# A change to a kernel

A Trainium2 kernel in raw Bass. Each change is traced through the code before it is run; then its result is given, and at the end why.

## The inputs

From the reference program:

~~~python
D_MODEL = 1024
BATCH = 1
SEQ = 512
DEPTH = 1
CONV_CH = D_MODEL
CONV_WIDTH = 31
N_HEADS = 16
HEAD_DIM = 64
ATTN_DIM = N_HEADS * HEAD_DIM
DILATION_GROUPS = ((128, 1), (512, 4), (2048, 16))
ATTN_BLOCK = 128
D_FF = 2816
FFN_CONV_WIDTH = 3
EPS = 1e-6
SPLITS = (2 * CONV_CH, 2 * CONV_CH + ATTN_DIM, 2 * CONV_CH + 2 * ATTN_DIM, 2 * CONV_CH + 3 * ATTN_DIM)
IN_COLS = 2 * CONV_CH + 3 * ATTN_DIM + 2 * D_MODEL
DEPTH_2 = 2
CHUNK = 64
Q_BLOCK = 128
N_MIXERS = 3
HEAD_DIM_2 = D_MODEL // N_HEADS
INNER = N_HEADS * HEAD_DIM_2
IDX_HEADS = 8
IDX_DIM = 64
TOPK_MAX = 256
DIFF_HEADS = N_HEADS // 2
DIFF_DIM = HEAD_DIM_2
ROPE_THETA = 10000.0
LN_EPS = 1e-5
RMS_EPS = 1e-5
ALPHA = (2.0 * DEPTH_2) ** 0.25
BETA = (8.0 * DEPTH_2) ** -0.25
A_IN = 4 * INNER + IDX_HEADS * IDX_DIM + IDX_HEADS + IDX_DIM
B_IN = 4 * INNER
C_IN = 4 * INNER
_drawn_inputs = setup_inputs
def setup_inputs(seed=0):
    out = dict(first_inputs(seed))
    for name, value in second_inputs(seed + 1).items():
        if name != "x":
            out[name + "_2"] = value
    return out
def setup_inputs(seed=0):
    import zlib
    import numpy as np
    out = dict(_drawn_inputs(seed))
    spreads = {}
    factors = {'gate_b': 8.0, 'conv_b': 3.847, 'q_norm_g': 3.914, 'k_norm_g': 3.407, 'ffn_conv_b': 3.867}
    for name, (base, spread) in spreads.items():
        noise = np.random.default_rng([zlib.crc32(name.encode()), seed]).standard_normal(out[name].shape)
        drawn = base * np.exp(spread * noise) if base else spread * noise
        out[name] = __import__('jax').numpy.asarray(drawn.astype(out[name].dtype))
    for name, factor in factors.items():
        out[name] = (out[name] * factor).astype(out[name].dtype)
    return out
~~~

## The kernel

This version passes the check below. Parts that the changes do not touch are left out, as marked.

~~~python
from contextlib import ExitStack
import concourse.bass as bass
import numpy as np
from concourse import mybir
F32 = mybir.dt.float32
F32R = mybir.dt.float32r
ALU = mybir.AluOpType
ACT = mybir.ActivationFunctionType
AX = mybir.AxisListType
P = 128
SEQ = 512
TT = SEQ // P
D = 1024
KT = D // P
HEADS = 16
HD = 64
# ... lines 17 to 19 left out
FT = FF // P
FCW = 3
IH = 8
# ... lines 23 to 25 left out
LN_EPS = 1e-5
ALPHA = 4.0 ** 0.25
SLAB = KT * P
SLOTS = 4
BIG = 1e30
MARK = -3e38
CREDIT = 8
# ... lines 33 to 40 left out
SLAB0, _n = {}, 0
for _name, _count in PHASES:
    SLAB0[_name] = _n
# ... lines 44 to 51 left out
TILE0, _n = {}, 8
for _name, _count in TILES:
    TILE0[_name] = _n
    _n += _count
PHASE_SLABS = dict(PHASES)
X0, X_TURNS, X_FREE = {}, {}, {}
# ... lines 58 to 60 left out
    X0[_name], X_TURNS[_name] = _hi, _turn
    X_FREE[_name] = SLAB_END[_after] if _after else 0
# ... lines 63 to 99 left out
def program(nc, x, wstream, consts, small, lnv, out):
    with ExitStack() as ctx:
# ... lines 102 to 104 left out
        def sem(name):
            if name not in sems:
                sems[name] = ctx.enter_context(nc.semaphore(name))
            return sems[name]
        PSUM = ctx.enter_context(nc.psum_tensor("PSUM", [P, 8, SEQ], F32))
        W_HI = fixed("W_HI", [P, SLOTS, SLAB], F32R)
        W_LO = fixed("W_LO", [P, SLOTS, SLAB], F32R)
        X_HI = fixed("X_HI", [P, KT, SEQ], F32R)
        X_LO = fixed("X_LO", [P, KT, SEQ], F32R)
        GATE_A = fixed("GATE_A", [P, KT, SEQ])
        GATE_B = fixed("GATE_B", [P, KT, SEQ])
# ... lines 116 to 121 left out
        row_ms = fixed("row_sums", [P, 2 * TT])
        qscale = fixed("qscale", [P, 1])
        X_SCALED = GATE_B[:, :, :].rearrange("p k s -> p (k s)").rearrange("p (t d) -> p t d", t=TT)
        RESIDUAL = GATE_B[:, :, :].rearrange("p k s -> p (k s)").rearrange("p (t d) -> p t d", t=TT)
        X_TOKENS = GATE_A[:, :, :].rearrange("p k s -> p (k s)").rearrange("p (t d) -> p t d", t=TT)
# ... lines 127 to 129 left out
        with nc.sbuf_tensor("O_HI", [P, TT, D], F32R) as O_HI:
            with nc.sbuf_tensor("O_LO", [P, TT, D], F32R) as O_LO:
# ... lines 132 to 137 left out
        with nc.sbuf_tensor("CONV_IN", [P, KT, SEQ + CW - 1], F32) as CONV_IN:
            pass
        CONV_LO = conv.enter_context(nc.sbuf_tensor("CONV_LO", [P, KT, SEQ], F32R))
        conv.enter_context(nc.sbuf_tensor("pad", [P, KT, CW - 1], F32))
# ... lines 142 to 146 left out
        CONV_SQ = CONV_IN[:, :, 0:SEQ]
        conv.close()
        att = scope.enter_context(ExitStack())
        def attention_buffer(name, shape, dt=F32):
            return att.enter_context(nc.sbuf_tensor(name, shape, dt))
        QK_HI = attention_buffer("QK_HI", [P, 2, 2, SEQ], F32R)
        QK_LO = attention_buffer("QK_LO", [P, 2, 2, SEQ], F32R)
        V_HI = attention_buffer("V_HI", [P, TT, 2, P], F32R)
        V_LO = attention_buffer("V_LO", [P, TT, 2, P], F32R)
        PROBS = attention_buffer("PROBS", [P, 2, 10 * P])
        PT_HI = attention_buffer("PT_HI", [P, 2, PT_BLOCKS, P], F32R)
        PT_LO = attention_buffer("PT_LO", [P, 2, PT_BLOCKS, P], F32R)
        soft_stats = attention_buffer("soft_stats", [P, 3, TT, 2])
        INVERSE = attention_buffer("INVERSE", [P, SEQ])
# ... lines 161 to 163 left out
        def index_buffer(name, shape, dt=F32):
            return ix.enter_context(nc.sbuf_tensor(name, shape, dt))
        INDEX_Q = index_buffer("INDEX_Q", [P, TT, SEQ])
        INDEX_KW = index_buffer("INDEX_KW", [P, TT, IH + HD])
        INDEX_KW_T = index_buffer("INDEX_KW_T", [P, SEQ])
        INDEX_K = index_buffer("INDEX_K", [P, TT, P])
# ... lines 170 to 178 left out
        def stick_buffer(name, shape, dt=F32):
            return stick.enter_context(nc.sbuf_tensor(name, shape, dt))
        STICK_QK_HI = stick_buffer("STICK_QK_HI", [P, 2, 2, SEQ], F32R)
        STICK_QK_LO = stick_buffer("STICK_QK_LO", [P, 2, 2, SEQ], F32R)
        STICK_V_HI = stick_buffer("STICK_V_HI", [P, TT, P], F32R)
        STICK_V_LO = stick_buffer("STICK_V_LO", [P, TT, P], F32R)
        STICK_LOGS = stick_buffer("STICK_LOGS", [P, 2, TRI_W + P])
        STICK_HI = stick_buffer("STICK_HI", [P, 2, TRI_W], F32R)
        STICK_LO = stick_buffer("STICK_LO", [P, 2, TRI_W], F32R)
        TRIANGLES = stick_buffer("TRIANGLES", [P, 4, P], F32R)
        NORM_GAINS = stick_buffer("NORM_GAINS", [P, 2, D])
        norm_stats = stick_buffer("norm_stats", [P, TT, 2, 6])
        mean_var = stick_buffer("mean_var", [P, TT, 2])
# ... lines 192 to 194 left out
        FFN_HI = ffn.enter_context(nc.sbuf_tensor("FFN_HI", [P, FT, SEQ], F32R))
        FFN_LO = ffn.enter_context(nc.sbuf_tensor("FFN_LO", [P, FT, SEQ], F32R))
# ... lines 197 to 212 left out
        def o_part(k):
            return slice(k * P, (k + 1) * P)
# ... lines 215 to 217 left out
        w_neg, slab_done = sem("w_neg"), sem("slab_done")
        tile_free = sem("tile_free")
# ... lines 220 to 223 left out
        ident = cst("ident")
# ... lines 225 to 236 left out
        def pair_turns(eng, pair):
            for i in range(PAIRS):
                pair(i, i % 2, first=i == 0, last=i == PAIRS - 1)
        block = ctx.enter_context(nc.Block())
        @block.sync
        def _(sp):
            for t in range(TT):
                sp.dma_start(X_TOKENS[:, t, :], x[t * P:(t + 1) * P, :]).then_inc(x_in[t], 16)
            sp.dma_start(CONST[:, :], consts).then_inc(const_in, 16)
            sp.dma_start(SMALLS[:, :], small).then_inc(const_in, 16)
# ... lines 247 to 255 stand in the diff
                r = n % SLOTS
                pool.wait_ge(w_hi_in[r], 16 * (n // SLOTS + 1))
                pool.tensor_scalar(W_LO[:, r, :], W_HI[:, r, :].bitcast(F32), -1.0, 0.0, ALU.mult, ALU.add)\
                    .then_inc(w_neg, 1)
                pool.wait_ge(w_neg, n + 1)
                pool.dma_start(W_LO[:, r, :], wstream[n], accum_op=ALU.add).then_inc(w_lo_in[r], 16)
            pool.memset(zero[:, :], 0.0).then_inc(sem("filled"), 1)
            for n in range(SLABS):
                if n >= SLOTS:
# ... lines 265 to 270 left out
        def _(pe):
            def slab_ready(n):
                pe.wait_ge(w_lo_in[n % SLOTS], 16 * (n // SLOTS + 1))
            def mm3(o, lh, ll, rh, rl, start, stop):
                pe.matmul(o, lh, rh, start=start, stop=False)
                pe.matmul(o, lh, rl, start=False, stop=False)
                return pe.matmul(o, ll, rh, start=False, stop=stop)
            def transpose_x(name, src, ready):
                for t in range(TT):
                    pe.wait_ge(*ready(t))
                    for k in range(KT):
# ... lines 282 to 309 stand in the diff
                        k = 2 * n + kk
                        if ready:
                            ready(k)
                        for t in range(TT):
                            a, w = slice(t * P, (t + 1) * P), slice(kk * SEQ, (kk + 1) * SEQ)
# ... lines 315 to 324 stand in the diff
                for i in range(0, turns):
                    for c in range(2):
                        t_half(4 * c, s0 + 8 * i + 4 * c, KT, X_HI, X_LO, t0 + 8 * i + 4 * c - 4)
            def slab_quarter(n, part, s0, bank, free):
                s = (s0 + n) % SLOTS
                if part == 0:
                    slab_ready(s0 + n)
                    pe.wait_ge(tile_free, free)
                for k in range(2 * part, 2 * part + 2):
                    w = slice(k * P, (k + 1) * P)
                    mm = mm3(PSUM[:, bank, :], W_HI[:, s, w], W_LO[:, s, w], X_HI[:, k, :], X_LO[:, k, :],
# ... lines 336 to 338 left out
            def softmax_attention(a, name, table, early):
                s0, t0 = SLAB0[name], TILE0[name]
# ... lines 341 to 343 left out
                def turn_qk(i):
                    for j in range(2):
# ... lines 346 to 348 left out
                        for t in range(TT):
                            mm = pe.transpose(PSUM[:, TURN_BANK[j], t * P:(t + 1) * P], QKV[:, j, t, o_part(i)], ident)
                        mm.then_inc(sem(f"{a}_turned"), 1)
                def scores(i, q):
# ... lines 353 to 356 left out
                    for part in range(3):
                        l, r = (QK_LO if part == 2 else QK_HI), (QK_LO if part == 1 else QK_HI)
                        for h in range(2):
                            d = slice(h * HD, (h + 1) * HD)
                            mm = pe.matmul(PSUM[:, SCORE_BANK[q % 2][h], 0:n], l[d, par, 0, c], r[d, par, 1, 0:n],
                                           start=part == 0, stop=part == 2)
                    mm.then_inc(sem(f"{a}_scores"), 1)
                def turn_p(i, q):
                    after(pe, f"{a}_exp", 8 * i + 2 * q + 2)
                    for h in range(2):
                        bank = TURN_BANK[q if q < 2 else h]
# ... lines 368 to 377 left out
                        for kb in range(q + 1):
                            k = PROB_AT[q] + kb * P
                            mm = pe.transpose(PSUM[:, bank, at + kb * P:at + (kb + 1) * P], PROBS[:, h, k:k + P], ident)
# ... lines 381 to 436 left out
            def stick_attention():
# ... lines 438 to 467 left out
                def values(i, h):
# ... lines 469 to 471 left out
                    for kb in range(TT):
                        w = slice(TRI_AT[kb], TRI_AT[kb] + SEQ - kb * P)
                        mm = mm3(PSUM[:, VALUE_BANK, kb * P:], STICK_V_HI[:, kb, :], STICK_V_LO[:, kb, :], STICK_HI[:, h, w],
                                 STICK_LO[:, h, w], kb == 0, kb == TT - 1)
                    mm.then_inc(sem("c_pv"), 1)
                def pair(i, par, first, last):
                    def quarters(j, a, b):
# ... lines 479 to 482 left out
                        for k in range(2 * a, 2 * b):
                            w = slice(k * P, (k + 1) * P)
                            mm = mm3(PSUM[:, STICK_SLAB_BANK, :], W_HI[:, s, w], W_LO[:, s, w], X_HI[:, k, :], X_LO[:, k, :],
# ... lines 486 to 517 left out
            for k in range(KT):
                pe.wait_ge(sem("conv_sq"), k + 1)
                mm = pe.matmul(PSUM[:, 4, :], cst("ones"), CONV_SQ[:, k, :], start=k == 0, stop=k == KT - 1)
            mm.then_inc(sem("conv_ms"), 1)
            pe.wait_ge(sem("conv_mean"), 1)
            t_half(4, SLAB0["v_tail"], KT, X_HI, X_LO, TILE0["v_tail"])
            f_phase("conv_out", lambda k: pe.wait_ge(sem("conv_lo"), k + 1), lambda k: CONV_HI[:, k, :],
                    lambda k: CONV_LO[:, k, :], upper=4)
# ... lines 526 to 554 stand in the diff
                for t in range(TT):
                    src = INDEX_Q[:, t, k * P:(k + 1) * P] if k < TT else INDEX_K[:, t, :]
                    mm = pe.transpose(PSUM[:, k, t * P:(t + 1) * P], src, ident)
                mm.then_inc(sem("i_turned"), 1)
            give(pe, "i_scores")
            pe.wait_ge(tile_free, TILE0["x_idx"] + 5)
            for u in range(3 * IH):
                qb, h = u // IH + 1, u % IH
                r = slice(h % 2 * HD, h % 2 * HD + HD)
                need(pe, "i_relu", u - 3)
                pe.matmul(PSUM[:, u % 4, 0:(qb + 1) * P], INDEX_Q_T[r, h // 2, qb * P:(qb + 1) * P],
                          INDEX_K_T[r, 0:(qb + 1) * P], start=True, stop=True).then_inc(sem("i_scores"), 1)
# ... lines 567 to 574 stand in the diff
                slab_ready(SLAB0["qk_b"] + j)
                for k in range(KT):
                    w = slice(k * P, (k + 1) * P)
                    ready(k)
                    mm = mm3(PSUM[:, j, :], W_HI[:, s, w], W_LO[:, s, w], X_HI[:, k, :], X_LO[:, k, :],
                             k == 0, k == KT - 1)
                mm.then_inc(slab_done, 1)
            s0 = SLAB0["v_b"]
            t_half(4, s0, KT, X_HI, X_LO, TILE0["qk_b"])
            need(pe, "c_qk_lo", 2)
            t_half(0, s0 + 4, KT, X_HI, X_LO, TILE0["qk_b"])
            give(pe, "c_z", "c_r", "c_pv")
# ... lines 587 to 593 stand in the diff
                act.wait_ge(slab_done, X_FREE[name])
                for k in range(KT):
                    act.wait_ge(sem("x_turned"), X_TURNS[name] + k + 1)
                    act.activation(X_HI[:, k, :], PSUM[:, k, :], ACT.Copy,
                                   scale=scale[:, k:k + 1] if scale is not None else 1.0).then_inc(sem("x_hi"), 1)
            def root_mean_squares(src, scratch, nth, ready):
                for t in range(TT):
                    act.wait_ge(*ready(t))
# ... lines 602 to 605 left out
                        .then_inc(sem("root"), 1)
            def load_root_table():
                act.activation(warm[:, :], zero[:, :], ACT.Sqrt).then_inc(sem("warmed"), 1)
            def copy_tokens(name, j0, turns=None, first_bank=0):
                s0 = SLAB0[name]
                turns = turns or PHASE_SLABS[name] // 8
                for i in range(0, turns):
                    for c in range(2):
                        act.wait_ge(slab_done, s0 + 8 * i + 4 * c + 4)
                        for t in range(TT):
                            dst = QKV[:, bass.ds(i + j0, 1), t, c * SEQ:(c + 1) * SEQ]
                            bank = (first_bank + 4 * c) % 8 + t
                            act.activation(dst, PSUM[:, bank:bank + 1, :], ACT.Copy).then_inc(tile_free, 1)
            def attention(a, sq, sk, name, table, early):
# ... lines 620 to 637 left out
                def pt_hi(i, q, h=None):
# ... lines 639 to 641 left out
                    if h is None:
                        dst, src = pt_block(PT_HI, slice(0, 2), q), \
                            PSUM[:, TURN_BANK[q], 0:2 * n].rearrange("p (h b c) -> p h b c", h=2, c=P)
                    else:
                        dst, src = pt_block(PT_HI, h, q), PSUM[:, TURN_BANK[h], 0:n].rearrange("p (b c) -> p b c", c=P)
# ... lines 647 to 727 left out
                gates(PAIRS, 1)
                out_hi(i)
            def layer_root(nth):
# ... lines 731 to 738 stand in the diff
            act.wait_ge(const_in, 32)
            copy_x("n1", sml("g1"))
            s0 = SLAB0["glu"]
            for i in range(0, 4):
                for m in range(2):
                    tile = bass.ds(2 * i + m, 1)
                    act.wait_ge(slab_done, s0 + 4 * i + 2 * m + 1)
# ... lines 746 to 790 left out
                act.activation(X_HI[:, k, :], GATE_A[:, k, :], ACT.Copy, scale=0.5).then_inc(sem("x_hi"), 1)
            load_root_table()
            root_mean_squares(RESIDUAL, X_TOKENS, 1, lambda t: (tile_free, TILE0["w_out"] + TT + t + 1))
# ... lines 794 to 796 left out
            for i in range(0, FT // 2):
# ... lines 798 to 806 left out
                    need(act, "up_conv", 8 * i + 4 * m + 2)
                    act.activation(FFN_CONV[:, 2 * m, :], FFN_CONV[:, 2 * m, :], ACT.Silu).then_inc(sem("up_silu"), 1)
                for m in range(2):
# ... lines 810 to 826 stand in the diff
                act.activation(dst, PSUM[:, k, :], ACT.Copy).then_inc(tile_free, 1)
            give(act, "i_relu")
            for u in range(3 * IH):
                n = (u // IH + 2) * P
                need(act, "i_scores", u + 1)
                need(act, "i_acc", u - 3)
                act.activation(INDEX_RELU[:, u % 4, 0:n], PSUM[:, u % 4, 0:n], ACT.Relu, scale=HD ** -0.5)\
# ... lines 834 to 840 left out
                act.wait_ge(sem("x_turned"), X_TURNS["n4"] + k + 1)
# ... lines 842 to 877 left out
                act.activation(X_HI[:, k, :], O_T[:, k, :], ACT.Copy).then_inc(sem("x_hi"), 1)
# ... lines 879 to 909 left out
        def _(dve):
            def lo_x(name, scale):
                for k in range(KT):
                    dve.wait_ge(sem("x_hi"), X0[name] + k + 1)
                    dve.scalar_tensor_tensor(X_LO[:, k, :], PSUM[:, k, :],
                                             scale[:, k:k + 1] if scale is not None else 1.0,
                                             X_HI[:, k, :].bitcast(F32), ALU.mult, ALU.subtract)\
                        .then_inc(sem("x_lo"), 1)
# ... lines 918 to 938 stand in the diff
                    for h in range(2):
                        dve.scalar_tensor_tensor(HEAD_BIAS[:, h, :], cst("dist"), cst("slopes")[:, 2 * i + h:2 * i + h + 1],
                                                 cst("nlnw"), ALU.mult, ALU.add).then_inc(sem("a_hb"), 1)
# ... lines 942 to 970 left out
                def pt_lo(i, q, h=None):
# ... lines 972 to 974 left out
                    if h is None:
                        src = PSUM[:, TURN_BANK[q], 0:2 * n].rearrange("p (h b c) -> p h b c", h=2, c=P)
                    else:
                        src = PSUM[:, TURN_BANK[h], 0:n].rearrange("p (b c) -> p b c", c=P)
                    dve.tensor_tensor(pt_block(PT_LO, both, q), src, pt_block(PT_HI, both, q).bitcast(F32),
                                      ALU.subtract).then_inc(sem(f"{a}_pt_lo"), 1)
                def gate(n):
# ... lines 982 to 988 left out
                    else:
                        after(dve, "b_gate", n + 1)
                        bank = OUT_BANK if early and n == 1 else SLAB_BANK
# ... lines 992 to 1062 left out
            def rope(src, heads, cos, sin, n):
# ... lines 1064 to 1072 left out
                    dve.wait_ge(step, 4 * n - 4)
                dve.tensor_tensor(a, v, c, ALU.mult).then_inc(step, 1)
                dve.tensor_tensor(b, v, s, ALU.mult).then_inc(step, 1)
# ... lines 1076 to 1117 stand in the diff
            step = sem("conv_step")
            for i in range(0, KT // 2):
                dve.wait_ge(tile_free, TILE0["glu"] + 4 * i + 4)
                for m in range(2):
                    v, g = CONV_IN[:, bass.ds(2 * i + m, 1), CW - 1:], CONV[:, bass.ds(2 * i + m, 1), :]
                    dve.tensor_tensor(v, v, g, ALU.mult).then_inc(sem("glu_mul"), 1)
                for tap in range(CW):
                    for m in range(2):
                        acc = CONV[:, bass.ds(2 * i + m, 1), :]
                        src = CONV_IN[:, bass.ds(2 * i + m, 1), tap:tap + SEQ]
# ... lines 1128 to 1168 left out
            for j in range(2):
                for t in range(TT):
                    v = QKV[:, j, t, :].rearrange("p (h e) -> p h e", e=HD)
                    dve.tensor_tensor(v, v, dup(head_ms[:, j * TT + t, :], HD), ALU.mult).then_inc(sem("q_normal"), 1)
            dve.wait_ge(sem("q_normal"), 8)
            attention("a", st_q, st_k, lambda q, h: HEAD_BIAS[:, h, (3 - q) * P:], "gates", A_QUARTERS, 0)
            def mix_lo(k):
                dve.wait_ge(sem("x_hi"), X0["mix"] + k + 1)
                dve.scalar_tensor_tensor(X_LO[:, k, :], GATE_A[:, k, :], 0.5, X_HI[:, k, :].bitcast(F32), ALU.mult,
                                         ALU.subtract).then_inc(sem("x_lo"), 1)
            s0 = SLAB0["attn_out"]
# ... lines 1180 to 1186 stand in the diff
                dve.wait_ge(sem("mixed"), k + 1)
                dve.sem_inc(tile_free, 1)
                if k:
# ... lines 1190 to 1197 stand in the diff
                for m in range(2):
                    for v in range(2):
                        b, n = 2 * m + v, 4 * m + 2 * v
# ... lines 1201 to 1211 left out
                for m in range(2):
                    need(dve, "up_silu", 2 * i + m + 1)
                    dve.tensor_tensor(FFN_CONV[:, 2 * m + 1, :], FFN_CONV[:, 2 * m + 1, :], FFN_CONV[:, 2 * m, :], ALU.mult)\
                        .then_inc(sem("u_mul"), 1)
                for m in range(2):
                    need(dve, "u_hi", 2 * i + m + 1)
# ... lines 1218 to 1225 stand in the diff
            for t in range(TT):
                rope(INDEX_Q[:, t, :], IH, trig("cos", t), trig("sin", t), t).then_inc(sem("rope_step"), 1)
            dve.wait_ge(tile_free, TILE0["idx"] + 6)
            for t in range(TT):
                rope(INDEX_KW[:, t, IH:], 1, trig("cos", t), trig("sin", t), TT + t).then_inc(sem("rope_step"), 1)
# ... lines 1231 to 1266 left out
            dve.tensor_scalar(MASK[:, :], MASK[:, :], MARK, BIG, ALU.not_equal, ALU.mult).then_inc(sem("masked"), 1)
            dve.wait_ge(tile_free, TILE0["kv2"] + 8)
# ... lines 1269 to 1271 left out
                        .then_inc(sem("rope_step"), 1)
            dve.wait_ge(sem("rope_step"), 4 * 16)
            dve.wait_ge(sem("masked"), 1)
# ... lines 1275 to 1290 stand in the diff
                                         STICK_QK_HI[:, par, j, :].bitcast(F32), ALU.mult, ALU.subtract)\
                    .then_inc(sem("c_qk_lo"), 1)
                need(dve, "c_qk_lo", 2 * i + j + 1)
# ... lines 1294 to 1342 left out
            def stick_pair(i, par, first, last):
# ... lines 1344 to 1359 left out
                if last:
                    for k in range(3):
                        stick_out_lo(k)
                    split_weights(i, 1)
                    for k in range(3, KT - 1):
                        stick_out_lo(k)
# ... lines 1366 to 1375 stand in the diff
    count = (dist >= 0) * ((dist <= 128) * 1.0 + (dist % 4 == 0) + (dist % 16 == 0))
    valid = count > 0
    c = {
        "ident": np.eye(P), "ones": np.ones((P, P)),
# ... lines 1380 to 1393 left out
def t_slabs(w, n=SEQ):
    kts = w.shape[0] // P
# ... lines 1396 to 1398 left out
def weight_stream(i):
    w_in, wa, wb, up = i["w_in"][0], i["w_in_a_2"][0], i["w_in_b_2"][0], i["w_up"][0]
# ... lines 1401 to 1405 left out
    parts = [
# ... lines 1407 to 1445 left out
~~~

## The check

Each version is built for the chip and then run in the instruction-level simulator with its race detector on. The run must end, and the outputs must be finite and agree with the reference within bounds. A version can fail by a data race, a semaphore race, a deadlock, NaN or inf, wrong values, a read of memory that it has not written, or a refusal by the build. The simulator fills memory that was never written with NaN and refuses most reads of bytes that still belong to an earlier tile.

## Change 1, to the kernel above

~~~diff
--- before.py
+++ after.py
@@ -247,9 +247,12 @@
             sp.wait_ge(tile_free, TILE0["attn_out"] + 8)
             sp.dma_start(RESIDUAL, x.rearrange("(t p) d -> p t d", p=P)).then_inc(sem("res_in"), 16)
             for t in range(TT):
-                sp.wait_ge(sem("normed"), TT + t + 1)
-                sp.dma_start(out[t * P:(t + 1) * P, :], RESIDUAL[:, t, :]).then_inc(sem("stored"), 16)
-            sp.wait_ge(sem("stored"), 16 * TT)
+                parts = 2 if t == TT - 1 else 1
+                for n in range(parts):
+                    c = slice(n * D // parts, (n + 1) * D // parts)
+                    sp.wait_ge(sem("normed"), TT + t + n + 1)
+                    sp.dma_start(out[t * P:(t + 1) * P, c], RESIDUAL[:, t, c]).then_inc(sem("stored"), 16)
+            sp.wait_ge(sem("stored"), 16 * (TT + 1))
         @block.gpsimd
         def _(pool):
             def remainder(n):
@@ -282,28 +285,53 @@
                         mm = pe.transpose(PSUM[:, k, t * P:(t + 1) * P], src[:, t, k * P:(k + 1) * P], ident)
                         if t == TT - 1:
                             mm.then_inc(sem("x_turned"), 1)
+            def turn_scaled(scaled, free):
+                for c in range(2):
+                    if c:
+                        pe.wait_ge(tile_free, free)
+                    for t in range(TT):
+                        if c == 0:
+                            pe.wait_ge(sem("x_scaled"), scaled + t + 1)
+                        for k in range(4 * c, 4 * c + 4):
+                            mm = pe.transpose(PSUM[:, k, t * P:(t + 1) * P], X_TOKENS[:, t, k * P:(k + 1) * P], ident)
+                            if t == TT - 1:
+                                mm.then_inc(sem("x_turned"), 1)
             def x_ready(name, least=0):
                 return lambda k: pe.wait_ge(sem("x_lo"), X0[name] + max(k, least) + 1)
-            def f_phase(name, ready, hi=lambda k: X_HI[:, k, :], lo=lambda k: X_LO[:, k, :], upper=0):
+            def f_phase(name, ready, hi=lambda k: X_HI[:, k, :], lo=lambda k: X_LO[:, k, :], upper=0, wide=False):
                 s0, t0 = SLAB0[name], TILE0[name]
                 def turn(i, first):
                     for j in range(4):
                         s = (s0 + 4 * i + j) % SLOTS
                         slab_ready(s0 + 4 * i + j)
-                        pe.wait_ge(tile_free, t0 - upper if first else t0 + 4 * i + j - 3)
+                        bank = j + 4 * (i % 2) * wide
+                        if wide:
+                            pe.wait_ge(tile_free, t0 + max(0, 4 * i + j - 7))
+                        else:
+                            pe.wait_ge(tile_free, t0 - upper if first else t0 + 4 * i + j - 3)
                         for k in range(KT):
                             w = slice(k * P, (k + 1) * P)
                             if first and j == 0:
                                 ready(k)
-                            mm = mm3(PSUM[:, j, :], W_HI[:, s, w], W_LO[:, s, w], hi(k), lo(k),
+                            mm = mm3(PSUM[:, bank, :], W_HI[:, s, w], W_LO[:, s, w], hi(k), lo(k),
                                      k == 0, k == KT - 1)
                         mm.then_inc(slab_done, 1)
                 turn(0, True)
                 for i in range(1, PHASE_SLABS[name] // 4):
                     turn(i, False)
-            def t_half(bank, s0, kts, hi, lo, free, ready=None):
+            def t_half(bank, s0, kts, hi, lo, free, ready=None, tokens=None, aside=None):
                 pe.wait_ge(tile_free, free)
-                for n in range(kts // 2):
+                def products(n, t):
+                    s = (s0 + n) % SLOTS
+                    for kk in range(2):
+                        k = 2 * n + kk
+                        if ready and t == 0:
+                            ready(k)
+                        a, w = slice(t * P, (t + 1) * P), slice(kk * SEQ, (kk + 1) * SEQ)
+                        lh, ll = (hi[:, t, o_part(k)], lo[:, t, o_part(k)]) if hi is O_HI else (hi[:, k, a], lo[:, k, a])
+                        mm = mm3(PSUM[:, bank + t, :], lh, ll, W_HI[:, s, w], W_LO[:, s, w], k == 0, k == kts - 1)
+                    return mm
+                def slab(n):
                     s = (s0 + n) % SLOTS
                     slab_ready(s0 + n)
                     for kk in range(2):
@@ -315,10 +343,24 @@
                             lh, ll = (hi[:, t, o_part(k)], lo[:, t, o_part(k)]) if hi is O_HI else (hi[:, k, a], lo[:, k, a])
                             mm = mm3(PSUM[:, bank + t, :], lh, ll, W_HI[:, s, w], W_LO[:, s, w], k == 0, k == kts - 1)
                     mm.then_inc(slab_done, 1)
-            def t_phase(name, ready=None, kts=KT, hi=X_HI, lo=X_LO, first_bank=0):
+                for n in range(kts // 2 - (2 if tokens else 0)):
+                    if aside and n == aside[0]:
+                        aside[1]()
+                    slab(n)
+                if tokens:
+                    for t in range(TT):
+                        for n in (kts // 2 - 2, kts // 2 - 1):
+                            if t == 0:
+                                slab_ready(s0 + n)
+                            mm = products(n, t)
+                            if t == TT - 1:
+                                mm.then_inc(slab_done, 1)
+                        if t < TT - 1:
+                            mm.then_inc(sem(tokens), 1)
+            def t_phase(name, ready=None, kts=KT, hi=X_HI, lo=X_LO, first_bank=0, ahead=0, tokens=None, aside=None):
                 s0, t0, n = SLAB0[name], TILE0[name], kts // 2
-                t_half(first_bank, s0, kts, hi, lo, t0 - first_bank, ready)
-                t_half(4 - first_bank, s0 + n, kts, hi, lo, t0)
+                t_half(first_bank, s0, kts, hi, lo, t0 - ahead, ready)
+                t_half(4 - first_bank, s0 + n, kts, hi, lo, t0, tokens=tokens, aside=aside)
             def t_loop(name, turns):
                 s0, t0 = SLAB0[name], TILE0[name]
                 pe.wait_ge(tile_free, t0)
@@ -526,29 +568,37 @@
             pe.wait_ge(tile_free, TILE0["gates"])
             softmax_attention("a", "gates", A_QUARTERS, 0)
             f_phase("attn_out", lambda k: pe.wait_ge(sem("a_ol"), k + 1), lambda k: O_HI[:, :, o_part(k)],
-                    lambda k: O_LO[:, :, o_part(k)])
-            t_phase("w_out", x_ready("mix"), first_bank=4)
-            transpose_x("n2", X_TOKENS, lambda t: (sem("x_scaled"), TT + t + 1))
+                    lambda k: O_LO[:, :, o_part(k)], wide=True)
+            t_phase("w_out", x_ready("mix"), ahead=4, tokens="w_out_token")
+            turn_scaled(TT, TILE0["up"])
             f_phase("up", x_ready("n2"))
-            t_phase("down", lambda k: pe.wait_ge(sem("u_lo"), k + 1 + CREDIT), FT, FFN_HI, FFN_LO, first_bank=4)
-            transpose_x("n3", RESIDUAL, lambda t: (tile_free, TILE0["idx"]))
+            def turn_residual(ks, bank, ready):
+                pe.wait_ge(tile_free, ready)
+                for t in range(TT):
+                    for k in ks:
+                        mm = pe.transpose(PSUM[:, bank + k - ks[0], t * P:(t + 1) * P], RESIDUAL[:, t, k * P:(k + 1) * P], ident)
+                        if t == TT - 1:
+                            mm.then_inc(sem("x_turned"), 1)
+            t_phase("down", lambda k: pe.wait_ge(sem("u_lo"), k + 1 + CREDIT), FT, FFN_HI, FFN_LO, first_bank=4,
+                    tokens="down_token", aside=(4, lambda: turn_residual(range(0, 4), 4, TILE0["down"] + 4)))
             s0, t0 = SLAB0["idx"], TILE0["idx"]
-            t_half(0, s0, KT, X_HI, X_LO, t0, x_ready("n3", 3))
+            t_half(4, s0, KT, X_HI, X_LO, t0 - 4, x_ready("n3", 3),
+                   aside=(1, lambda: turn_residual(range(4, 8), 0, TILE0["down"] + 8)))
             s, n = (s0 + 4) % SLOTS, IH + HD
             slab_ready(s0 + 4)
             for k in range(KT):
                 w = slice(k * n, (k + 1) * n)
-                mm = mm3(PSUM[0:n, 4, :], W_HI[:, s, w], W_LO[:, s, w], X_HI[:, k, :], X_LO[:, k, :],
+                mm = mm3(PSUM[0:n, 0, :], W_HI[:, s, w], W_LO[:, s, w], X_HI[:, k, :], X_LO[:, k, :],
                          k == 0, k == KT - 1)
             mm.then_inc(slab_done, 1)
             s0, t0, i0 = SLAB0["q2"], TILE0["q2"], TILE0["idx"]
-            t_half(0, s0, KT, X_HI, X_LO, i0 + 4)
+            t_half(4, s0, KT, X_HI, X_LO, i0 + 4)
             pe.wait_ge(tile_free, i0 + 5)
             for t in range(TT):
-                mm = pe.transpose(PSUM[:, 5, t * n:(t + 1) * n], INDEX_KW_T[0:n, t * P:(t + 1) * P],
+                mm = pe.transpose(PSUM[:, 1, t * n:(t + 1) * n], INDEX_KW_T[0:n, t * P:(t + 1) * P],
                                   CONST[0:n, C_AT["ident"].start:C_AT["ident"].start + n])
             mm.then_inc(sem("i_kw"), 1)
-            t_half(4, s0 + 4, KT, X_HI, X_LO, t0)
+            t_half(0, s0 + 4, KT, X_HI, X_LO, t0)
             pe.wait_ge(tile_free, TILE0["x_idx"])
             pe.wait_ge(sem("i_roped"), TT + 1)
             for k in range(TT + 1):
@@ -567,8 +617,8 @@
             need(pe, "i_relu", 3 * IH)
             t_loop("kv2", 2)
             softmax_attention("b", "g2", B_QUARTERS, B_EARLY)
-            t_phase("out_a", lambda k: pe.wait_ge(sem("b_ol"), k + 1), hi=O_HI, lo=O_LO)
-            transpose_x("n4", X_TOKENS, lambda t: (sem("x_scaled"), 2 * TT + t + 1))
+            t_phase("out_a", lambda k: pe.wait_ge(sem("b_ol"), k + 1), hi=O_HI, lo=O_LO, tokens="out_a_token")
+            turn_scaled(2 * TT, TILE0["qk_b"])
             ready = x_ready("n4", 1)
             for j in range(2):
                 s = (SLAB0["qk_b"] + j) % SLOTS
@@ -587,7 +637,7 @@
             pe.wait_ge(tile_free, TILE0["stick"])
             pe.wait_ge(sem("c_tables"), 4)
             stick_attention()
-            t_phase("out_b", x_ready("c"))
+            t_phase("out_b", x_ready("c"), tokens="out_b_token")
         @block.scalar
         def _(act):
             def copy_x(name, scale):
@@ -731,8 +781,9 @@
                 act.wait_ge(sem("b_ol" if nth == 1 else "x_lo"), KT if nth == 1 else X0["c"] + KT)
                 act.dma_start(NORM_GAINS[:, :, :], lnv[:, nth - 1, :].partition_broadcast(P)).then_inc(sem("ln_in"), 16)
                 load_root_table()
-                act.wait_ge(sem("variance"), nth)
-                act.activation(mean_var[:, :, 1:2], mean_var[:, :, 1:2], ACT.Sqrt).then_inc(sem("ln_root"), 1)
+                for t in range(TT):
+                    act.wait_ge(sem("variance"), TT * (nth - 1) + t + 1)
+                    act.activation(mean_var[:, t, 1:2], mean_var[:, t, 1:2], ACT.Sqrt).then_inc(sem("ln_root"), 1)
             act.wait_ge(sem("filled"), 2)
             load_root_table()
             root_mean_squares(X_TOKENS, X_SCALED, 0, lambda t: (x_in[t], 16))
@@ -810,17 +861,20 @@
                     need(act, "u_mul", 2 * i + m + 1)
                     act.activation(FFN_HI[:, bass.ds(2 * i + m, 1), :], FFN_CONV[:, 2 * m + 1:2 * m + 2, :], ACT.Copy)\
                         .then_inc(sem("u_hi"), 1)
-            copy_x("n3", None)
+            act.wait_ge(slab_done, X_FREE["n3"])
+            for k in range(KT):
+                act.wait_ge(sem("x_turned"), X_TURNS["n3"] + k + 1)
+                act.activation(X_HI[:, k, :], PSUM[:, (k + 4) % KT, :], ACT.Copy).then_inc(sem("x_hi"), 1)
             s0 = SLAB0["idx"]
             act.wait_ge(slab_done, s0 + 4)
             for t in range(TT):
-                act.activation(INDEX_Q[:, t, :], PSUM[:, t, :], ACT.Copy).then_inc(tile_free, 1)
+                act.activation(INDEX_Q[:, t, :], PSUM[:, 4 + t, :], ACT.Copy).then_inc(tile_free, 1)
             act.wait_ge(slab_done, s0 + 5)
-            act.activation(INDEX_KW_T[0:IH + HD, :], PSUM[0:IH + HD, 4, :], ACT.Copy).then_inc(tile_free, 1)
+            act.activation(INDEX_KW_T[0:IH + HD, :], PSUM[0:IH + HD, 0, :], ACT.Copy).then_inc(tile_free, 1)
             act.wait_ge(sem("i_kw"), 1)
-            act.activation(INDEX_KW[:, :, :], PSUM[:, 5, 0:TT * (IH + HD)].rearrange("p (t n) -> p t n", t=TT),
+            act.activation(INDEX_KW[:, :, :], PSUM[:, 1, 0:TT * (IH + HD)].rearrange("p (t n) -> p t n", t=TT),
                            ACT.Copy).then_inc(tile_free, 1)
-            copy_tokens("q2", 0)
+            copy_tokens("q2", 0, first_bank=4)
             for k in range(TT + 1):
                 act.wait_ge(sem("i_turned"), k + 1)
                 dst = INDEX_Q_T[:, k, :] if k < TT else INDEX_K_T[:, :]
@@ -918,21 +972,23 @@
             def lo_sbuf(src, name, k):
                 dve.wait_ge(sem("x_hi"), X0[name] + k + 1)
                 dve.tensor_tensor(X_LO[:, k, :], src, X_HI[:, k, :].bitcast(F32), ALU.subtract).then_inc(sem("x_lo"), 1)
-            def rms_scale(src, dst, nth):
-                for t in range(TT):
-                    dve.wait_ge(sem("root"), TT * nth + t + 1)
-                    dve.reciprocal(row_ms[:, 4 + t:5 + t], row_ms[:, 4 + t:5 + t]).then_inc(sem("inv_root"), 1)
-                    dve.wait_ge(sem("inv_root"), TT * nth + t + 1)
-                    dve.tensor_scalar(dst[:, t, :], src[:, t, :], row_ms[:, 4 + t:5 + t], None, ALU.mult)\
-                        .then_inc(sem("x_scaled"), 1)
-            def add_residual(name, first_bank=0):
+            def rms_scale(src, dst, nth, t):
+                dve.wait_ge(sem("root"), TT * nth + t + 1)
+                dve.reciprocal(row_ms[:, 4 + t:5 + t], row_ms[:, 4 + t:5 + t]).then_inc(sem("inv_root"), 1)
+                dve.wait_ge(sem("inv_root"), TT * nth + t + 1)
+                dve.tensor_scalar(dst[:, t, :], src[:, t, :], row_ms[:, 4 + t:5 + t], None, ALU.mult)\
+                    .then_inc(sem("x_scaled"), 1)
+            def token_done(name, c, t):
                 n = PHASE_SLABS[name] // 2
-                for c in range(2):
+                if c == 0 or t == TT - 1:
                     dve.wait_ge(slab_done, SLAB0[name] + n * (c + 1))
-                    for t in range(TT):
-                        r = RESIDUAL[:, t, c * SEQ:(c + 1) * SEQ]
-                        bank = (first_bank + 4 * c) % 8 + t
-                        dve.tensor_tensor(r, PSUM[:, bank, :], r, ALU.add).then_inc(tile_free, 1)
+                else:
+                    dve.wait_ge(sem(name + "_token"), t + 1)
+            def add_residual(name, c, t, first_bank=0):
+                token_done(name, c, t)
+                r = RESIDUAL[:, t, c * SEQ:(c + 1) * SEQ]
+                bank = (first_bank + 4 * c) % 8 + t
+                dve.tensor_tensor(r, PSUM[:, bank, :], r, ALU.add).then_inc(tile_free, 1)
             def attention(a, sq, sk, bias, name, table, early):
                 t0 = TILE0[name]
                 def head_bias(i):
@@ -1076,42 +1132,38 @@
                 dve.wait_ge(step, 4 * n + 2)
                 dve.tensor_tensor(half(v, 0), half(a, 0), half(b, 1), ALU.subtract).then_inc(step, 1)
                 return dve.tensor_tensor(half(v, 1), half(a, 1), half(b, 0), ALU.add)
-            def layer_statistics(name, nth):
-                s0, f0 = SLAB0[name], TILE0[name]
-                for c in range(2):
-                    dve.wait_ge(slab_done, s0 + 4 * c + 4)
-                    for t in range(TT):
-                        r = RESIDUAL[:, t, c * SEQ:(c + 1) * SEQ]
-                        dve.scalar_tensor_tensor(r, r, ALPHA, PSUM[:, 4 * c + t, :], ALU.mult, ALU.add)\
-                            .then_inc(tile_free, 1)
-                    for t in range(TT):
-                        dve.wait_ge(tile_free, f0 + 4 * c + t + 1)
-                        dve.bn_stats(norm_stats[:, t, c, :], RESIDUAL[:, t, c * SEQ:(c + 1) * SEQ]).then_inc(sem("stats"), 1)
-                for t in range(TT):
-                    dve.wait_ge(sem("stats"), 8 * nth - 8 + 4 + t + 1)
-                    dve.bn_aggr(mean_var[:, t, :], norm_stats[:, t, :, :]).then_inc(sem("aggr"), 1)
-                dve.wait_ge(sem("aggr"), TT * nth)
-                dve.tensor_scalar(mean_var[:, :, 1:2], mean_var[:, :, 1:2], LN_EPS, None, ALU.add).then_inc(sem("variance"), 1)
-            def inverse_deviation(nth):
-                dve.wait_ge(sem("ln_root"), nth)
-                dve.reciprocal(mean_var[:, :, 1:2], mean_var[:, :, 1:2]).then_inc(sem("ln_inv"), 1)
-                dve.wait_ge(sem("ln_inv"), nth)
-            def centred_gain(nth):
+            def layer_part(name, nth, c, t):
+                f0, r = TILE0[name], RESIDUAL[:, t, c * SEQ:(c + 1) * SEQ]
+                token_done(name, c, t)
+                dve.scalar_tensor_tensor(r, r, ALPHA, PSUM[:, 4 * c + t, :], ALU.mult, ALU.add).then_inc(tile_free, 1)
+                dve.wait_ge(tile_free, f0 + 4 * c + t + 1)
+                dve.bn_stats(norm_stats[:, t, c, :], r).then_inc(sem("stats"), 1)
+            def layer_variance(nth, t):
+                dve.wait_ge(sem("stats"), 8 * nth - 8 + 4 + t + 1)
+                dve.bn_aggr(mean_var[:, t, :], norm_stats[:, t, :, :]).then_inc(sem("aggr"), 1)
+                dve.wait_ge(sem("aggr"), TT * (nth - 1) + t + 1)
+                dve.tensor_scalar(mean_var[:, t, 1:2], mean_var[:, t, 1:2], LN_EPS, None, ALU.add).then_inc(sem("variance"), 1)
+            def inverse_deviation(nth, t):
+                dve.wait_ge(sem("ln_root"), TT * (nth - 1) + t + 1)
+                dve.reciprocal(mean_var[:, t, 1:2], mean_var[:, t, 1:2]).then_inc(sem("ln_inv"), 1)
+                dve.wait_ge(sem("ln_inv"), TT * (nth - 1) + t + 1)
+            def centred_gain(nth, t):
                 dve.wait_ge(sem("ln_in"), 16 * nth)
-                for t in range(TT):
-                    r = RESIDUAL[:, t, :]
-                    dve.scalar_tensor_tensor(r, r, mean_var[:, t, 0:1], NORM_GAINS[:, 0, :], ALU.subtract, ALU.mult)\
-                        .then_inc(sem("gained"), 1)
-            def deviation_bias(nth):
-                for t in range(TT):
-                    r = RESIDUAL[:, t, :]
-                    dve.wait_ge(sem("gained"), TT * (nth - 1) + t + 1)
-                    dve.scalar_tensor_tensor(r, r, mean_var[:, t, 1:2], NORM_GAINS[:, 1, :], ALU.mult, ALU.add)\
+                r = RESIDUAL[:, t, :]
+                dve.scalar_tensor_tensor(r, r, mean_var[:, t, 0:1], NORM_GAINS[:, 0, :], ALU.subtract, ALU.mult)\
+                    .then_inc(sem("gained"), 1)
+            def deviation_bias(nth, t, parts=1):
+                dve.wait_ge(sem("gained"), TT * (nth - 1) + t + 1)
+                for n in range(parts):
+                    c = slice(n * D // parts, (n + 1) * D // parts)
+                    r = RESIDUAL[:, t, c]
+                    dve.scalar_tensor_tensor(r, r, mean_var[:, t, 1:2], NORM_GAINS[:, 1, c], ALU.mult, ALU.add)\
                         .then_inc(sem("normed"), 1)
             dve.sem_inc(tile_free, 8)
             dve.memset(eps[:, :], EPS).then_inc(sem("filled"), 1)
             dve.memset(CONV_IN[:, :, 0:CW - 1], 0.0).then_inc(sem("padded"), 1)
-            rms_scale(X_TOKENS, X_SCALED, 0)
+            for t in range(TT):
+                rms_scale(X_TOKENS, X_SCALED, 0, t)
             lo_x("n1", sml("g1"))
             dve.tensor_scalar(half_gate_b[:, :], sml("gate_b"), 0.5, None, ALU.mult).then_inc(sem("half_bias"), 1)
             dve.wait_ge(sem("padded"), 1)
@@ -1180,7 +1232,7 @@
             for k in range(KT):
                 g = GATE_A[:, k, :]
                 dve.wait_ge(slab_done, s0 + k + 1)
-                dve.scalar_tensor_tensor(GATE_B[:, k, :], GATE_B[:, k, :], 1.0, PSUM[:, k % 4, :], ALU.add, ALU.mult)\
+                dve.scalar_tensor_tensor(GATE_B[:, k, :], GATE_B[:, k, :], 1.0, PSUM[:, k, :], ALU.add, ALU.mult)\
                     .then_inc(sem("y_b"), 1)
                 dve.wait_ge(sem("y_b"), k + 1)
                 dve.tensor_tensor(g, g, GATE_B[:, k, :], ALU.add).then_inc(sem("mixed"), 1)
@@ -1190,8 +1242,13 @@
                     mix_lo(k - 1)
             mix_lo(KT - 1)
             dve.wait_ge(sem("res_in"), 16)
-            add_residual("w_out", 4)
-            rms_scale(RESIDUAL, X_TOKENS, 1)
+            for t in range(TT):
+                add_residual("w_out", 0, t)
+            for t in range(TT):
+                add_residual("w_out", 1, t)
+                if t:
+                    rms_scale(RESIDUAL, X_TOKENS, 1, t - 1)
+            rms_scale(RESIDUAL, X_TOKENS, 1, TT - 1)
             lo_x("n2", sml("g2"))
             give(dve, "up_conv", "u_mul", "u_lo")
             for i in range(0, FT // 2):
@@ -1218,8 +1275,13 @@
                     u = bass.ds(2 * i + m, 1)
                     dve.tensor_tensor(FFN_LO[:, u, :], FFN_CONV[:, 2 * m + 1:2 * m + 2, :], FFN_HI[:, u, :].bitcast(F32),
                                       ALU.subtract).then_inc(sem("u_lo"), 1)
-            add_residual("down", 4)
-            lo_x("n3", None)
+            for c in range(2):
+                for t in range(TT):
+                    add_residual("down", c, t, 4)
+                for k in range(4 * c, 4 * c + 4):
+                    dve.wait_ge(sem("x_hi"), X0["n3"] + k + 1)
+                    dve.tensor_tensor(X_LO[:, k, :], PSUM[:, (k + 4) % KT, :], X_HI[:, k, :].bitcast(F32), ALU.subtract)\
+                        .then_inc(sem("x_lo"), 1)
             def trig(name, t):
                 return cst(name).rearrange("p (t e) -> p t e", e=32)[:, t, :]
             dve.wait_ge(tile_free, TILE0["idx"] + 4)
@@ -1275,16 +1337,25 @@
             def chosen(q, h):
                 return MASK[:, MB_AT[q]:MB_AT[q] + (q + 1) * P] if q else cst("chunk")
             attention("b", -(HD ** -0.5), 1.0, chosen, "g2", B_QUARTERS, B_EARLY)
-            layer_statistics("out_a", 1)
-            inverse_deviation(1)
+            def scaled(t):
+                inverse_deviation(1, t)
+                dve.tensor_scalar(X_TOKENS[:, t, :], RESIDUAL[:, t, :], mean_var[:, t, 0:1], mean_var[:, t, 1:2],
+                                  ALU.subtract, ALU.mult).then_inc(sem("x_scaled"), 1)
             for t in range(TT):
-                dve.tensor_scalar(X_TOKENS[:, t, :], RESIDUAL[:, t, :], mean_var[:, t, 0:1], mean_var[:, t, 1:2], ALU.subtract, ALU.mult)\
-                    .then_inc(sem("x_scaled"), 1)
+                layer_part("out_a", 1, 0, t)
+            for t in range(TT):
+                layer_part("out_a", 1, 1, t)
+                layer_variance(1, t)
+                if t:
+                    scaled(t - 1)
+            scaled(TT - 1)
             for k in range(KT):
                 dve.wait_ge(sem("x_gained"), k + 1)
                 lo_sbuf(O_T[:, k, :], "n4", k)
-            centred_gain(1)
-            deviation_bias(1)
+            for t in range(TT):
+                centred_gain(1, t)
+            for t in range(TT):
+                deviation_bias(1, t)
             def stick_qk_lo(i, par, j, bank):
                 need(dve, "c_qk_hi", 2 * i + j + 1)
                 dve.scalar_tensor_tensor(STICK_QK_LO[:, par, j, :], PSUM[:, bank, :], (HD ** -0.5, 1.0)[j],
@@ -1366,10 +1437,14 @@
                     stick_output(i, 1, 3 * i)
                     stick_out_lo(KT - 1)
             pair_turns(dve, stick_pair)
-            layer_statistics("out_b", 2)
-            centred_gain(2)
-            inverse_deviation(2)
-            deviation_bias(2)
+            for t in range(TT):
+                layer_part("out_b", 2, 0, t)
+            for t in range(TT):
+                layer_part("out_b", 2, 1, t)
+                layer_variance(2, t)
+                centred_gain(2, t)
+                inverse_deviation(2, t)
+                deviation_bias(2, t, 2 if t == TT - 1 else 1)
 def constants():
     p, s = np.arange(P)[:, None], np.arange(SEQ)[None, :]
     dist = (3 * P + p - s).astype(np.float64)
~~~

### Trace

1. The diff, in order.
 - sync: the last token tile is stored in two column halves. `normed` waits become `TT + t + n + 1` and the `stored` total becomes 16*5.
 - PE: new `turn_scaled`, and `f_phase(wide)` on banks 0-7. `t_half` gains `tokens` and `aside`; `t_phase` gains `ahead`.
 - PE calls: `attn_out` is wide and `w_out` starts at bank 0. The n3 transposes move inside `down` and `idx`. idx/q2 swap bank halves, and out_a/out_b get tokens.
 - ACT: a per-token Sqrt in `layer_root`, n3 banks `(k + 4) % KT`, idx banks 4-7, 0 and 1, and q2 with `first_bank=4`.
 - DVE: `rms_scale`, `add_residual` and the layer norm are split per token, and `attn_out` reads bank `k`.

2. Wide `attn_out`: eight slabs, i=0 on banks 0-3 and i=1 on banks 4-7. The wait is `t0 + max(0, 4*i + j - 7)`, which is t0 for every slab. Are banks 4-7 still read by attention? The first slab runs `ready(k)` for k=0..7, reaching `a_ol` 8, so every attention output was consumed, and tile_free t0 covers the gates tiles. DVE waits `slab_done` s0+k+1 and reads bank k: slab 5 wrote bank 4+1=5 and k=5 reads bank 5. Closed.

3. `w_out` first half: banks 0-3 with `t0 - 4`, i.e. attn_out+4. DVE increments once per k after reading bank k, so banks 0-3 are read. The second half uses banks 4-7 and waits t0 = attn_out+8. `x_ready("mix")` still guards X_LO for k=0..7 in the first half. Closed.

4. Tokens, KT=8: slabs 0 and 1 run normally. Then for each t, n=2 and n=3 give k=4..7 into bank 4+t, with start only at k=0 and stop at k=7. Token increments occur at t=0,1,2; at t=3 each slab increments `slab_done` once, total 4. Could the ring starve? Two slabs are held together, in slots (s0+2)%4 and (s0+3)%4, and SLOTS is 4; `slab_ready` is called for both at t=0. For down, kts=22: slabs 0-8 are normal and 9, 10 are held. DVE waits token t+1 for t<3 and `slab_done` s0+2n for t=3. PE finishes bank 4+t before DVE reads it, and next writes 5+t. The Trainium skill's PSUM page makes two engines on one bank and quadrant an error; here the banks differ. The TensorE page says matmuls complete in program order, so the token on the last matmul of bank 4+t covers that bank.

5. `turn_scaled` for n2: the first write to banks 0-3 follows `x_scaled` TT+1. That follows `root`, which ACT raised after tile_free w_out+5, past the four c=0 adds. Banks 4-7 wait for TILE0["up"], the count after w_out's eight adds. x_turned order is k=0..3, then 4..7, as ACT expects. ACT's scratch and DVE's result both use X_TOKENS[:, t], ordered by `root`; PE's `w_out` operands are X_HI/X_LO, not GATE_A. For n4 the same call waits qk_b, which `v_b` already waited for with only out_a's adds done. Any n4 increment of tile_free would stand in left-out lines; the visible DVE line waits on `x_gained`. Closed as far as printed.

6. `down` first half: banks 4-7 wait t0, stricter than the old t0-4. Up's tiles are evacuated without needing `down`, so no cycle. Second half on banks 0-3: before slab 4, `turn_residual(range(0,4), 4, down+4)`. Four c=0 adds on banks 4-7 and RESIDUAL columns 0-511 have incremented tile_free; the transposes read exactly columns 0-511. DVE's later adds write columns 512-1023, disjoint.

7. Is there a cycle around n3? DVE, after c=0, waits `x_hi` 1..4. ACT waits X_FREE["n3"] (definition left out) and x_turned 1..4 from the aside. Even if X_FREE meant the end of down, PE needs nothing more from ACT or DVE to finish down: its aside needed only down+4. Then DVE's c=1 adds use tokens. PE's idx starts on banks 4-7 with t0-4 = down+4; do unread transposes get overwritten? `x_ready("n3", 3)` forces x_lo +4 before the first matmul, after ACT and DVE read banks 4-7. Closed.

8. idx aside at n=1: waits down+8 and transposes k=4..7 into banks 0-3. DVE reaches those adds after lo k=0..3, which needs only the first aside. Slab 1 uses k=2,3; slab 2 asks x_lo +5, supplied by the second aside. `(k+4)%8` gives k=4 bank 0, k=7 bank 3. Closed.

9. KW: bank 0 is written after slab 3 required x_lo +8, so its transpose was read. q2's first half on banks 4-7 waits i0+4, ACT's four INDEX_Q copies from 4+t. Bank 1 takes the KW transpose after i0+5; q2's second half on banks 0-3 waits t0 = i0+6, after both KW evacuations. `copy_tokens` gives c=0 banks 4-7 and c=1 `(4+4)%8`=0. Agreement.

10. Layer norm nth=1: stats reach 4+t+1 with part (1,t). aggr t+1, variance t+1, ln_root t+1 and ln_inv t+1 follow the loops. nth=2 starts from 8, 4, 4, 4 and 4. DVE issues variance(t) before scaled(t-1), so ACT never waits on a later DVE wait. ACT writes column t while DVE touches other columns. The VectorE page warns that DRAIN does not protect a same-engine statistic; stats, aggr, ln_inv, gained and tile_free waits cover each such read. `centred_gain(2, t)` follows an aggr wait and `ln_in` 32.

11. `normed`: 4 after nth=1, then 5, 6, 7 for t=0..2, and 8, 9 for the last halves. sync waits 5, 6, 7, 8, 9. `stored` gets five increments of 16 and the final wait is 80. NORM_GAINS is sliced with the same c. Four new semaphore names are small against the 256 on the core, of which some are reserved.

12. Forecast: no fault follows from the printed lines. The riskiest access is idx's first matmul over banks 4-7 on only down+4; `x_ready("n3", 3)` closes it. Remaining doubt lies in the left-out placement of mean_var and the TILES table.

Verdict before the run: it passes the check (chance of passing: 88 in 100).

### Result

The version passed the check. It also gave the right result on a Trainium2 chip.

## Why change 1 passed

A near version failed with a data race:

~~~text
PsumBankConflict: PSUM bank conflict (core 0): DVE READ(PSUM) and the earlier PE WRITE(PSUM) both use PSUM bank 2, partitions 0-31, and nothing orders them: the earlier instruction is PE instruction #2603 and engine DVE is only synchronized with PE instructions through #2588.
Prior Instruction I-4426 :  PE Matmult out=[dt.float32@PSUM_set+1024:[[4096, 128], [1, 128]]] in=[dt.float32@CONST_set:[[2064, 128], [1, 128]], dt.float32@GATE_A_set+256:[[4096, 128], [1, 128]]] start_tensor_calc=True stop_tensor_calc=True is_transpose=True tile_size=(128, 128) tile_position=(0, 0) 
[cut]
~~~

From that version to this one (the hunks that bear on the fault; 4 others are left out):

~~~diff
--- before.py
+++ after.py
@@ -286,7 +286,18 @@
                         if t == TT - 1:
                             mm.then_inc(sem("x_turned"), 1)
+            def turn_scaled(scaled, free):
+                for c in range(2):
+                    if c:
+                        pe.wait_ge(tile_free, free)
+                    for t in range(TT):
+                        if c == 0:
+                            pe.wait_ge(sem("x_scaled"), scaled + t + 1)
+                        for k in range(4 * c, 4 * c + 4):
+                            mm = pe.transpose(PSUM[:, k, t * P:(t + 1) * P], X_TOKENS[:, t, k * P:(k + 1) * P], ident)
+                            if t == TT - 1:
+                                mm.then_inc(sem("x_turned"), 1)
             def x_ready(name, least=0):
                 return lambda k: pe.wait_ge(sem("x_lo"), X0[name] + max(k, least) + 1)
-            def f_phase(name, ready, hi=lambda k: X_HI[:, k, :], lo=lambda k: X_LO[:, k, :], upper=0):
+            def f_phase(name, ready, hi=lambda k: X_HI[:, k, :], lo=lambda k: X_LO[:, k, :], upper=0, wide=False):
                 s0, t0 = SLAB0[name], TILE0[name]
                 def turn(i, first):
@@ -343,7 +358,7 @@
                         if t < TT - 1:
                             mm.then_inc(sem(tokens), 1)
-            def t_phase(name, ready=None, kts=KT, hi=X_HI, lo=X_LO, first_bank=0, tokens=None, aside=None):
+            def t_phase(name, ready=None, kts=KT, hi=X_HI, lo=X_LO, first_bank=0, ahead=0, tokens=None, aside=None):
                 s0, t0, n = SLAB0[name], TILE0[name], kts // 2
-                t_half(first_bank, s0, kts, hi, lo, t0 - first_bank, ready)
+                t_half(first_bank, s0, kts, hi, lo, t0 - ahead, ready)
                 t_half(4 - first_bank, s0 + n, kts, hi, lo, t0, tokens=tokens, aside=aside)
             def t_loop(name, turns):
@@ -554,11 +569,11 @@
             softmax_attention("a", "gates", A_QUARTERS, 0)
             f_phase("attn_out", lambda k: pe.wait_ge(sem("a_ol"), k + 1), lambda k: O_HI[:, :, o_part(k)],
-                    lambda k: O_LO[:, :, o_part(k)])
-            t_phase("w_out", x_ready("mix"), first_bank=4, tokens="w_out_token")
-            transpose_x("n2", X_TOKENS, lambda t: (sem("x_scaled"), TT + t + 1))
+                    lambda k: O_LO[:, :, o_part(k)], wide=True)
+            t_phase("w_out", x_ready("mix"), ahead=4, tokens="w_out_token")
+            turn_scaled(TT, TILE0["up"])
             f_phase("up", x_ready("n2"))
             def turn_residual(ks, bank, ready):
+                pe.wait_ge(tile_free, ready)
                 for t in range(TT):
-                    pe.wait_ge(tile_free, ready(t))
                     for k in ks:
                         mm = pe.transpose(PSUM[:, bank + k - ks[0], t * P:(t + 1) * P], RESIDUAL[:, t, k * P:(k + 1) * P], ident)
@@ -1229,7 +1244,7 @@
             dve.wait_ge(sem("res_in"), 16)
             for t in range(TT):
-                add_residual("w_out", 0, t, 4)
+                add_residual("w_out", 0, t)
             for t in range(TT):
-                add_residual("w_out", 1, t, 4)
+                add_residual("w_out", 1, t)
                 if t:
                     rms_scale(RESIDUAL, X_TOKENS, 1, t - 1)
~~~

The easiest place to break is the n2 transpose. It starts per token while DVE is still adding later tokens out of PSUM.

The near version called `add_residual("w_out", 1, t, 4)`, so c=1 reads bank `(4 + 4) % 8 + t` = t. Its `transpose_x` waited only for `x_scaled` TT+t+1, then wrote all eight banks for that token. The message's write has output offset 1024 = 2*512 and input `GATE_A_set+256`, so it is k=2, t=0 into bank 2. `x_scaled` TT+1 comes after the t=1 add, so the DVE read of bank 2 is the t=2 add, which nothing orders against the transpose. DVE was synchronized only through #2588, and the transpose is #2603: the gap of 15 is the twelve matmuls of token t=3 and the transposes k=0, 1 and 2, so #2588 is the last matmul of token t=2, for which that add waits.

The rule, from the message and the PSUM page, is one bank and quadrant with no order between two engines. Different data in the bank does not help.

Here `w_out` fills banks 0-3 first. `x_scaled` TT+1 then follows all four c=0 adds, so banks 0-3 are read. `turn_scaled` guards banks 4-7 with `pe.wait_ge(tile_free, free)`, where free is `TILE0["up"]`, after all eight adds. `turn_residual` likewise waits for a whole half, `TILE0["down"] + 4`, before it writes banks 4-7.

The trace in hindsight. Step 5 decided it: banks 0-3 follow the c=0 adds, and banks 4-7 wait for `TILE0["up"]`. Steps 6 to 8 did the same for the n3 transposes. Step 12 ranked idx's first matmul as riskiest; the near run shows the per-token n2 transpose was the place that broke.

Steps 5, 7, 9 and 10 leaned partly on left-out lines: the `TILES` counts (such as q2 at idx+6), `X_FREE`, and where `mean_var` lies beside O_HI and O_LO. The simulator's pass settles those doubts for the checker; the chip run separately gave the right result.

To carry over. When transposes start per token while another engine still evacuates PSUM per token, list every bank each transpose writes and require a wait that covers the last read of each bank, since a wait for that one token's data does not free the other tokens' banks.
